# A change to a kernel

A Trainium2 kernel in raw Bass. Each change is traced through the code before it is run; then its result is given, and at the end why.

## The inputs

From the reference program:

~~~python
D_MODEL = 1024
BATCH = 1
SEQ = 1024
DEPTH = 2
N_HEADS_A = 8
HEAD_DIM_A = 64
ROPE_DIM_A = HEAD_DIM_A // 4
DILATED_BRANCHES = ((128, 1), (512, 4), (2048, 16))
MLA_HEADS = 8
MLA_NOPE = 64
MLA_ROPE = 32
MLA_V = 64
MLA_Q_RANK = 256
MLA_KV_RANK = 128
ROPE_THETA = 500000.0
Q_BLOCK = 128
MIX_A = N_HEADS_A * HEAD_DIM_A
MIX_B = MLA_HEADS * MLA_V
ATTN_IN = 3 * MIX_A + MLA_Q_RANK + MLA_KV_RANK + MLA_ROPE
D_INNER = 2 * D_MODEL
SSD_HEADDIM = 64
SSD_HEADS = D_INNER // SSD_HEADDIM
SSD_GROUPS = 4
D_STATE = 128
D_CONV = 4
CHUNK = 256
XBC_DIM = D_INNER + 2 * SSD_GROUPS * D_STATE
SSD_IN = D_INNER + XBC_DIM + SSD_HEADS
N_GROUPS = 4
EXPERTS_PER_GROUP = 8
N_EXPERTS = N_GROUPS * EXPERTS_PER_GROUP
TOP_K_IN_GROUP = 2
D_EXPERT = 512
MOE_BLOCK = 128
NORM_EPS = 1e-6
kernel_name = 'hybrid_dilated_mla_ssd_hmoe'
~~~

The reference program's inputs, by name, type and shape:

~~~text
x: float32 [1, 1024, 1024]
positions: int32 [1, 1024]
attn_norm: float32 [1, 1024]
w_in_attn: float32 [1, 1024, 1952]
mla_q_norm: float32 [1, 256]
w_uq: float32 [1, 256, 768]
mla_kv_norm: float32 [1, 128]
w_ukv: float32 [1, 128, 1024]
w_out_attn: float32 [1, 1024, 1024]
ssd_norm: float32 [1, 1024]
w_in_ssd: float32 [1, 1024, 5152]
conv_w: float32 [1, 4, 3072]
conv_b: float32 [1, 3072]
dt_bias: float32 [1, 32]
a_log: float32 [1, 32]
d_skip: float32 [1, 32]
gate_norm: float32 [1, 2048]
w_out_ssd: float32 [1, 2048, 1024]
moe_norm: float32 [2, 1024]
w_group: float32 [2, 1024, 4]
b_group: float32 [2, 4]
w_router: float32 [2, 1024, 32]
b_router: float32 [2, 32]
w_gate: float32 [2, 32, 1024, 512]
w_up: float32 [2, 32, 1024, 512]
w_down: float32 [2, 32, 512, 1024]
final_norm: float32 [1024]
~~~

## The kernel

This version passes the check below. Parts that the changes do not touch are left out, as marked.

~~~python
import math
from contextlib import ExitStack
import numpy as np
import concourse.bass as bass
from concourse import mybir
F32 = mybir.dt.float32
I32 = mybir.dt.int32
F32R = mybir.dt.float32r
ALU = mybir.AluOpType
ACT = mybir.ActivationFunctionType
AX = mybir.AxisListType
P = 128
D = 1024
S = 1024
NT = S // P
ND = D // P
HALF = 512
EPS = 1e-6
NEG = -1e30
HA, DH, ROPE_A = 8, 64, 16
HB, NOPE, ROPE_B, DV = 8, 64, 32, 64
KB = NOPE + ROPE_B
# ... lines 23 to 28 left out
HG = HS // G
# ... lines 30 to 32 left out
NG, EPG, NE, DE = 4, 8, 32, 512
NL = NG + NE
# ... lines 35 to 44 left out
V_BR = V_GATE + DI // P
# ... lines 46 to 49 left out
C_ID = 0
C_MASKA = C_ID + P
C_MASKB = C_MASKA + S
C_UPPER = C_MASKB + S
# ... lines 54 to 56 left out
C_ONES = C_ROTB + KB
C_IOTA = C_ONES + P
C_TOK = C_IOTA + P
C_FA = C_TOK + NT
C_FB = C_FA + 1
C_DESC = C_FB + 1
C_GDESC = C_DESC + EPG
C_BLK = C_GDESC + NG
NC_ = C_BLK + (NBLK - NE)
def constants():
    c = np.zeros((P, NC_), np.float32)
    c[:, C_ID:C_ID + P] = np.eye(P)
# ... lines 69 to 76 stand in the diff
    def rotation(size, starts, half):
        r = np.zeros((size, size), np.float32)
        for s in starts:
            for n in range(half):
                r[s + half + n, s + n] = -1.0
                r[s + n, s + half + n] = 1.0
        return r
    c[:, C_ROTA:C_ROTA + P] = rotation(P, (0, DH), ROPE_A // 2)
    c[:KB, C_ROTB:C_ROTB + KB] = rotation(KB, (0,), ROPE_B // 2)
    c[:, C_ONES:C_ONES + P] = 1.0
    c[:, C_IOTA:C_IOTA + P] = i
    c[:, C_TOK:C_TOK + NT] = q + P * np.arange(NT)[None, :]
    def frequencies(rot):
        return (np.float32(THETA) ** (-np.arange(0, rot, 2, dtype=np.float32) / np.float32(rot))).astype(np.float32)
    for s in (0, DH):
        c[s:s + ROPE_A, C_FA] = np.tile(frequencies(ROPE_A), 2)
    c[:ROPE_B, C_FB] = np.tile(frequencies(ROPE_B), 2)
    c[:, C_DESC:C_DESC + EPG] = EPG - np.arange(EPG)
    c[:, C_GDESC:C_GDESC + NG] = NG - np.arange(NG)
    c[:, C_BLK:C_BLK + NBLK - NE] = np.arange(NBLK - NE)
    return c
PRIMED = 4
class Stage:
    def __init__(self, nc, name):
        self.nc, self.name, self.ctx, self.sems, self.loop_sems = nc, name, ExitStack(), [], []
    def __enter__(self):
        return self
    def sb(self, name, shape, dt=F32):
        return self.ctx.enter_context(self.nc.sbuf_tensor(f"{self.name}_{name}", shape, dt))
    def ps(self, name, shape, dt=F32):
        return self.ctx.enter_context(self.nc.psum_tensor(f"{self.name}_{name}", shape, dt))
    def sem(self, name, primed=True):
        s = self.nc.alloc_semaphore(f"{self.name}_{name}")
        self.sems.append(s)
        if primed:
            self.loop_sems.append(s)
        return s
    def primed_block(self):
        for s in self.loop_sems:
            self.nc.sync.sem_inc(s, PRIMED)
        self.nc.all_engine_barrier()
        return self.ctx.enter_context(self.nc.Block())
# ... lines 119 to 133 left out
    def __init__(self, eng, sem, base=0):
        self.eng, self.sem, self.base, self.n = eng, sem, base, 0
# ... lines 136 to 139 left out
def load_stage(nc, K, A):
    with Stage(nc, "load") as st:
        loaded, chain, angle, sine = st.sem("loaded"), st.sem("chain"), st.sem("angle"), st.sem("sine")
        pos = st.sb("pos", [P, S], I32)
        ang, turns, *r = (K.B3[:, n, :] for n in range(6))
        block = st.ctx.enter_context(nc.Block())
        @block.sync
        def _(sp):
            sp.dma_start(pos[:, :], A["positions"].partition_broadcast(P)).then_inc(loaded, 16)
            sp.dma_start(K.consts[:, :], A["consts"]).then_inc(loaded, 16)
            sp.dma_start(K.vecs[:, :], A["vecs"]).then_inc(loaded, 16)
            sp.dma_start(K.X[:, :, :], A["x"].rearrange("(t p) d -> p t d", p=P)).then_inc(loaded, 16)
# ... lines 152 to 174 left out
        def _(act):
            for n, (size, c, s) in enumerate(((P, K.cosA, K.sinA), (KB, K.cosB, K.sinB))):
                act.wait_ge(angle, n + 1)
                nc.scalar.activation(s[0:size, :], r[2 * n][0:size, :], ACT.Sin)
                nc.scalar.activation(c[0:size, :], r[2 * n + 1][0:size, :], ACT.Sin).then_inc(sine, 1)
def norm_stage(nc, K, gain, name, hn_dram=None, final=None, prefetch=None, split=False):
    with Stage(nc, name) as st:
        loaded, squares, mean, root, rstd_ok = (st.sem(n) for n in ("loaded", "squares", "mean", "root", "rstd_ok"))
        rows, turned, kept, lowered = (st.sem(n) for n in ("rows", "turned", "kept", "lowered"))
# ... lines 184 to 190 left out
        tp = [st.ps(f"tp{a}", [P, ND, P]) for a in range(2)]
        block = st.ctx.enter_context(nc.Block())
# ... lines 193 to 252 left out
        def _(pe):
            if final is not None:
                return
            for t in range(NT):
                pe.wait_ge(rows, t + 1)
                if t >= 2:
                    pe.wait_ge(kept, t - 1)
                for j in range(ND):
                    last = nc.tensor.transpose(tp[t % 2][:, j, :], hn[t % 2][:, j * P:(j + 1) * P], K.ident)
                last.then_inc(turned, 1)
        @block.sync
        def _(sp):
            if final is not None:
                sp.dma_start(gf[:, :], final.partition_broadcast(P)).then_inc(loaded, 16)
# ... lines 267 to 269 left out
            for t in range(NT):
                sp.wait_ge(kept if final is not None else rows, t + 1)
# ... lines 272 to 277 left out
def qk_stage(nc, K, A):
    with Stage(nc, "qk") as st:
        SETS = range(2)
        w = [st.sb(f"w{s}", [P, ND, P]) for s in SETS]
        raw, t1, res = ([K.B2[:, 2 * n + s, :] for s in SETS] for n in range(3))
        prj = [st.ps(f"prj{s}", [P, S]) for s in SETS]
        rot = [st.ps(f"rot{s}", [P, S]) for s in SETS]
        wl, pd, rd, td, ro, st_ = ([st.sem(f"{n}{s}") for s in SETS] for n in
                                   ("w_loaded", "projected", "raw_ready", "turned", "rope_steps", "stored"))
        zeroed, filled = st.sem("zeroed"), st.sem("filled", primed=False)
        block = st.primed_block()
# ... lines 289 to 292 left out
        def _(pool):
            nc.gpsimd.memset(zeros, 0.0).then_inc(zeroed, 1)
            pool.wait_ge(zeroed, 1 + PRIMED)
            for b in range(NE, NBLK):
                pool.dma_start(K.Y[b * P:(b + 1) * P, :], zeros).then_inc(filled, 16)
            pool.wait_ge(filled, 16 * (NBLK - NE))
            pool.nop()
        @block.sync
        def _(sp):
            with sp.Fori(0, HA // 2) as i:
                for s in SETS:
                    sp.wait_ge(pd[s], i + PRIMED)
                    sp.dma_start(w[s][:, :, :], win[:, :, bass.ds(i * P + s * MIX_A, P)]).then_inc(wl[s], 16)
        @block.tensor
        def _(pe):
            with pe.Fori(0, HA // 2) as i:
                for s in SETS:
                    pe.wait_ge(wl[s], (i + 1) * 16 + PRIMED)
                    pe.wait_ge(rd[s], i + PRIMED)
                    for h in range(2):
                        for k in range(ND):
                            last = nc.tensor.matmul(prj[s][:, h * HALF:(h + 1) * HALF], w[s][:, k, :],
                                                    K.B1[:, k, h * HALF:(h + 1) * HALF], start=(k == 0), stop=(k == ND - 1))
                    last.then_inc(pd[s], 1)
                for s in SETS:
                    pe.wait_ge(rd[s], i + 1 + PRIMED)
                    pe.wait_ge(ro[s], i * 4 + PRIMED)
                    for h in range(2):
                        last = nc.tensor.matmul(rot[s][:, h * HALF:(h + 1) * HALF], K.rotA, raw[s][:, h * HALF:(h + 1) * HALF],
                                                start=True, stop=True)
                    last.then_inc(td[s], 1)
        @block.scalar
        def _(act):
            with act.Fori(0, HA // 2) as i:
                for s in SETS:
# ... lines 328 to 334 stand in the diff
            for s in SETS:
                act.wait_ge(st_[s], 16 * (HA // 2) + PRIMED)
            act.nop()
        @block.vector
        def _(dve):
            with dve.Fori(0, HA // 2) as i:
                for s in SETS:
                    dve.wait_ge(rd[s], i + 1 + PRIMED)
                    nc.vector.tensor_tensor(t1[s], raw[s], K.cosA[:, :], ALU.mult).then_inc(ro[s], 1)
                    dve.wait_ge(td[s], i + 1 + PRIMED)
                    dve.wait_ge(st_[s], i * 16 + PRIMED)
                    nc.vector.tensor_tensor(res[s], rot[s][:, :], K.sinA[:, :], ALU.mult).then_inc(ro[s], 1)
                    dve.wait_ge(ro[s], i * 4 + 2 + PRIMED)
                    nc.vector.tensor_tensor(res[s], res[s], t1[s], ALU.add).then_inc(ro[s], 2)
def v_stage(nc, K, A):
    LOW = QR + KVR + ROPE_B
    with Stage(nc, "v") as st:
# ... lines 352 to 355 left out
        pv = [st.ps(f"pv{a}", [P, MIX_A]) for a in range(2)]
        pl = [st.ps(f"pl{a}", [P, LOW]) for a in range(2)]
        tp = [st.ps(f"tp{a}", [P, 4, P]) for a in range(2)]
        loaded, loaded2, vdone, ldone, vkept, lkept, sq, sc, root, td, tk = (st.sem(n) for n in (
            "wv_loaded", "wl_loaded", "v_done", "low_done", "v_kept", "low_kept", "squares", "scaled", "root", "turned", "turn_kept"))
        block = st.ctx.enter_context(nc.Block())
        win = A["w_in_attn"].rearrange("(k p) n -> p k n", p=P)
        @block.sync
        def _(sp):
            sp.dma_start(wv[:, :, :], win[:, :, 2 * MIX_A:3 * MIX_A]).then_inc(loaded, 16)
            sp.dma_start(wl[:, :, :], win[:, :, 3 * MIX_A:ATTN_IN]).then_inc(loaded2, 16)
        @block.tensor
        def _(pe):
            def turn(t):
                pe.wait_ge(sc, 4 * t + 4)
                if t >= 2:
                    pe.wait_ge(tk, 3 * (t - 1))
                for j in range(3):
                    nc.tensor.transpose(tp[t % 2][:, j, :], low[t % 2][:, j * P:(j + 1) * P], K.ident)
                nc.tensor.transpose(tp[t % 2][0:ROPE_B, 3, :], low[t % 2][:, QR + KVR:LOW], K.ident).then_inc(td, 1)
            for t in range(NT):
                pe.wait_ge(loaded, 16)
# ... lines 378 to 392 left out
        def _(act):
            for t in range(NT):
                act.wait_ge(vdone, t + 1)
                nc.scalar.activation(K.B3[:, t, 0:MIX_A], pv[t % 2][:, :], ACT.Copy).then_inc(vkept, 1)
                act.wait_ge(ldone, t + 1)
                if t >= 2:
                    act.wait_ge(td, t - 1)
                nc.scalar.activation(low[t % 2][:, :], pl[t % 2][:, :], ACT.Copy).then_inc(lkept, 1)
                act.wait_ge(sq, 4 * t + 4)
                nc.scalar.activation(rstd[:, 2 * t:2 * t + 2], ss[:, 2 * t:2 * t + 2], ACT.Sqrt).then_inc(root, 1)
        @block.vector
        def _(dve):
            for t in range(NT):
# ... lines 406 to 419 left out
                nc.vector.tensor_scalar(low[a][:, 0:QR], low[a][:, 0:QR], rstd[:, c:c + 1], None, ALU.mult).then_inc(sc, 1)
                nc.vector.tensor_scalar(low[a][:, QR:QR + KVR], low[a][:, QR:QR + KVR], rstd[:, c + 1:c + 2], None, ALU.mult).then_inc(sc, 2)
                dve.wait_ge(td, t + 1)
                g = K.vecs[:, V_QN:V_QN + 3].unsqueeze(2).to_broadcast([P, 3, P])
                nc.vector.tensor_tensor(K.lowT[:, :, t * P:(t + 1) * P], tp[a][:, 0:3, :], g, ALU.mult).then_inc(tk, 1)
                nc.vector.tensor_copy(K.krT[:, t * P:(t + 1) * P], tp[a][0:ROPE_B, 3, :]).then_inc(tk, 2)
def mla_stage(nc, K, A):
    with Stage(nc, "mla") as st:
        wq, wkv = st.sb("wq", [P, QR // P, HB * KB]), st.sb("wkv", [P, HB, NOPE + DV])
        raw, t1, res, kn = ([K.B2[0:r, 2 * n + a, :] for a in range(2)] for n, r in enumerate((KB, KB, KB, NOPE)))
        prj, rot = st.ps("prj", [P, S]), st.ps("rot", [P, S])
        pk = st.ps("pk", [P, S])
        pv = [st.ps(f"pv{a}", [P, HB * DV]) for a in range(2)]
        loaded, projected, raw_ok, turned, ro, shared, kdone, kkept, vdone, vkept = (st.sem(n) for n in (
# ... lines 434 to 436 left out
        block = st.ctx.enter_context(nc.Block())
        @block.sync
        def _(sp):
            sp.dma_start(wq[:, :, :], A["w_uq"].rearrange("(k p) n -> p k n", p=P)).then_inc(loaded, 16)
            sp.dma_start(wkv[:, :, :], A["w_ukv"].rearrange("p (h n) -> p h n", h=HB)).then_inc(loaded, 16)
            for n in range(HB + 1):
                sp.wait_ge(ro, 4 * n + 4)
                if n == 0:
                    for h in range(HB):
                        sp.dma_start(K.KB[h, 0:ROPE_B, :], res[0][0:ROPE_B, :]).then_inc(shared, 16)
                    continue
                sp.dma_start(K.QB[n - 1, :, :], res[n % 2][:, :]).then_inc(stored[n % 2], 16)
                sp.wait_ge(kkept, n)
                sp.dma_start(K.KB[n - 1, ROPE_B:KB, :], kn[n % 2][:, :]).then_inc(kstored[n % 2], 16)
            sp.wait_ge(shared, 16 * HB)
            for a in range(2):
                sp.wait_ge(stored[a], 16 * (HB // 2))
                sp.wait_ge(kstored[a], 16 * (HB // 2))
            sp.nop()
        @block.tensor
        def _(pe):
            pe.wait_ge(loaded, 32)
            for n in range(HB + 1):
                rows = ROPE_B if n == 0 else KB
                if n:
                    h = n - 1
                    pe.wait_ge(raw_ok, n)
                    for half in range(2):
                        for k in range(QR // P):
                            last = nc.tensor.matmul(prj[0:KB, half * HALF:(half + 1) * HALF], wq[:, k, h * KB:(h + 1) * KB],
                                                    K.lowT[:, k, half * HALF:(half + 1) * HALF], start=(k == 0), stop=(k == 1))
# ... lines 468 to 470 left out
                    for half in range(2):
                        last = nc.tensor.matmul(pk[0:NOPE, half * HALF:(half + 1) * HALF], wkv[:, h, 0:NOPE],
                                                K.lowT[:, 2, half * HALF:(half + 1) * HALF], start=True, stop=True)
# ... lines 474 to 479 left out
                pe.wait_ge(raw_ok, n + 1)
                if n:
                    pe.wait_ge(ro, 4 * n)
                for half in range(2):
                    last = nc.tensor.matmul(rot[0:rows, half * HALF:(half + 1) * HALF], K.rotB[0:rows, 0:rows],
                                            raw[n % 2][0:rows, half * HALF:(half + 1) * HALF], start=True, stop=True)
                last.then_inc(turned, 1)
        @block.scalar
        def _(act):
            nc.scalar.activation(raw[0][0:ROPE_B, :], K.krT[:, :], ACT.Copy).then_inc(raw_ok, 1)
            for n in range(1, HB + 1):
# ... lines 491 to 497 stand in the diff
                nc.scalar.activation(kn[n % 2][:, :], pk[0:NOPE, :], ACT.Copy).then_inc(kkept, 1)
                act.wait_ge(vdone, n)
                nc.scalar.activation(K.B3[:, n - 1, MIX_A:], pv[(n - 1) % 2][:, :], ACT.Copy).then_inc(vkept, 1)
        @block.vector
        def _(dve):
            for n in range(HB + 1):
                rows, a = ROPE_B if n == 0 else KB, n % 2
                dve.wait_ge(raw_ok, n + 1)
                nc.vector.tensor_tensor(t1[a][0:rows, :], raw[a][0:rows, :], K.cosB[0:rows, :], ALU.mult).then_inc(ro, 1)
                dve.wait_ge(turned, n + 1)
                if n == 2:
                    dve.wait_ge(shared, 16 * HB)
                if n >= 3:
                    dve.wait_ge(stored[n % 2], 16 * ((n - 1) // 2))
# ... lines 512 to 705 stand in the diff
                dve.wait_ge(done, t + 1)
                nc.vector.tensor_tensor(K.X[:, t, :], K.X[:, t, :], py[t % 2][:, :], ALU.add).then_inc(added, 1)
def attention_layer(nc, K, A):
    with Stage(nc, "attn_layer") as outer:
        ctx, K.wo_loaded = outer.ctx, outer.sem("wo_loaded")
        def sb(name, shape):
            return ctx.enter_context(nc.sbuf_tensor(name, shape, F32))
        K.B2, K.B3, K.B1 = (sb(n, [P, ND, S]) for n in ("B2", "B3", "B1"))
        with ExitStack() as early:
            def tmp(name, shape):
                return early.enter_context(nc.sbuf_tensor(name, shape, F32))
            K.lowT, K.krT = tmp("lowT", [P, 3, S]), tmp("krT", [ROPE_B, S])
            K.cosA, K.sinA, K.cosB, K.sinB = (tmp(n, [P, S]) for n in ("cosA", "sinA", "cosB", "sinB"))
            load_stage(nc, K, A)
            norm_stage(nc, K, V_ATTN, "norm_a")
            qk_stage(nc, K, A)
            v_stage(nc, K, A)
# ... lines 723 to 730 stand in the diff
    with Stage(nc, "gate") as st:
        raw = [st.sb(f"raw{a}", [P, 2, HALF]) for a in range(2)]
        wh, wl = ([st.sb(f"{n}{a}", [P, ND, HALF], F32R) for a in range(2)] for n in ("w_high", "w_low"))
        wdt = st.sb("wdt", [P, ND, HS])
        wdt_h, wdt_l = st.sb("wdt_high", [P, ND, HS], F32R), st.sb("wdt_low", [P, ND, HS], F32R)
        z = [st.sb(f"z{a}", [P, HALF]) for a in range(2)]
        pos, ab, u, ln, rate = (st.sb(n, [P, NT, HS]) for n in ("pos", "ab", "u", "ln", "rate"))
        pz = [st.ps(f"pz{a}", [P, HALF]) for a in range(2)]
        pdt, pcs = st.ps("pdt", [P, NT, HS]), st.ps("pcs", [P, 2, NT, HS])
        raw_loaded = [st.sem(f"raw_loaded{a}") for a in range(2)]
        high_ok, low_ok, dt_high, dt_low = (st.sem(n) for n in ("w_high_ready", "w_low_ready", "dt_high_ready", "dt_low_ready"))
# ... lines 742 to 745 left out
        block = st.primed_block()
        win = A["w_in_ssd"].rearrange("(k p) n -> p k n", p=P)
        ROUNDS = DI // HALF // 2
# ... lines 749 to 751 left out
        def _(sp):
            sp.dma_start(wdt[:, :, :], win[:, :, DI + XBC:SSD_IN]).then_inc(dt_loaded, 16)
            with sp.Fori(0, ROUNDS) as i:
                for a in range(2):
                    for q in range(Q):
                        sp.wait_ge(low_ok, i * (2 * Q) + (a * Q + q - 1) + PRIMED)
                        sp.dma_start(raw[q % 2][:, :, :], win[:, 2 * q:2 * q + 2, bass.ds((i * 2 + a) * HALF, HALF)]).then_inc(raw_loaded[q % 2], 16)
        @block.gpsimd
        def _(pool):
# ... lines 761 to 765 left out
            with pool.Fori(0, ROUNDS) as i:
                for a in range(2):
                    for q in range(Q):
# ... lines 769 to 771 left out
                        Qe.tensor_tensor(wh[a][:, part, :], raw[q % 2][:, :, :], K.ones[:, 0:2].unsqueeze(2).to_broadcast([P, 2, HALF]), ALU.mult).then_inc(high_ok, 1)
# ... lines 773 to 794 left out
        def _(act):
            act.wait_ge(small_in, 1 + PRIMED)
            nc.scalar.activation(ab[:, :, :], ab[:, :, :], ACT.Exp)
            nc.scalar.activation(rate[:, :, :], rate[:, :, :], ACT.Exp).then_inc(small_out, 1)
# ... lines 799 to 853 left out
def conv_stage(nc, K, A):
    LEFT = CONV - 1
    with Stage(nc, "conv") as st:
        raw = [st.sb(f"raw{a}", [P, ND, P]) for a in range(2)]
# ... lines 858 to 862 left out
        prj = [st.ps(f"prj{a}", [P, S]) for a in range(2)]
        w_loaded, high_ok, low_ok, tap_loaded, done, u_ok, steps, c_ok, stored = ([st.sem(f"{n}{a}") for a in range(2)] for n in (
            "w_loaded", "w_high_ready", "w_low_ready", "tap_loaded", "done", "u_ready", "steps", "c_ready", "stored"))
        padded = st.sem("padded")
        block = st.primed_block()
# ... lines 868 to 870 left out
        def _(sp):
            with sp.Fori(0, ROUNDS) as i:
                for a in range(2):
                    sp.wait_ge(low_ok[a], i + PRIMED)
                    sp.dma_start(raw[a][:, :, :], win[:, :, bass.ds((i * 2 + a) * P + DI, P)]).then_inc(w_loaded[a], 16)
                    sp.wait_ge(c_ok[a], i + PRIMED)
                    sp.dma_start(tap[a][:, :], A["conv"][bass.ds(i * 2 + a, 1)].rearrange("a p n -> p (a n)")).then_inc(tap_loaded[a], 16)
# ... lines 878 to 890 left out
        def _(pool):
            with pool.Fori(0, ROUNDS) as i:
                for a in range(2):
                    pool.wait_ge(w_loaded[a], i * 16 + 16 + PRIMED)
                    pool.wait_ge(done[a], i + PRIMED)
                    nc.gpsimd.tensor_tensor(wh[a][:, :, :], raw[a][:, :, :], K.ones[:, 0:ND].unsqueeze(2).to_broadcast([P, ND, P]), ALU.mult).then_inc(high_ok[a], 1)
                    pool.wait_ge(high_ok[a], i + 1 + PRIMED)
                    nc.gpsimd.tensor_tensor(wl[a][:, :, :], raw[a][:, :, :], bits(wh[a][:, :, :]), ALU.subtract).then_inc(low_ok[a], 1)
# ... lines 899 to 934 left out
def scan_stage(nc, K, A, early_dma):
    GW = HG * HD
    with Stage(nc, "scan") as st:
        PAR = range(2)
        RING = 4
# ... lines 940 to 951 left out
        pr, px, pyi, py, pst = st.ps("pr", [P, HG, P]), st.ps("px", [P, GW]), st.ps("pyi", [P, GW]), st.ps("py", [P, GW]), st.ps("pst", [P, GW])
        loaded, y_stored = [st.sem(f"loaded{a}") for a in range(RING)], [st.sem(f"y_stored{a}") for a in range(RING)]
# ... lines 954 to 959 left out
        block = st.primed_block()
# ... lines 961 to 1134 left out
def ssd_out_stage(nc, K, A):
    NK, GP = DI // P // 2, G // 2
    PASSES = 2
    ITEMS = PASSES * NT
    with Stage(nc, "sout") as st:
        w, loaded = K.w_out, K.wo_loaded
# ... lines 1141 to 1144 left out
        tp = [st.ps(f"tp{a}", [P, NK, P]) for a in range(2)]
        py = [st.ps(f"py{a}", [P, D]) for a in range(2)]
        mean, root, rstd_ok, scaled, turned, kept, high_ok, low_ok, w_high, w_low, done, added = (st.sem(n) for n in (
# ... lines 1148 to 1150 left out
        block = st.ctx.enter_context(nc.Block())
# ... lines 1152 to 1179 left out
        def _(dve):
            V = nc.vector
            def scale(n):
# ... lines 1183 to 1218 left out
        def _(pe):
            def turn(n):
                pe.wait_ge(scaled, n + 1)
                if n >= 2:
                    pe.wait_ge(kept, n - 1)
                rows = y[n % 2][:, :, :].rearrange("p g n -> p (g n)")
                for j in range(NK):
                    last = nc.tensor.transpose(tp[n % 2][:, j, :], rows[:, j * P:(j + 1) * P], K.ident)
                last.then_inc(turned, 1)
# ... lines 1228 to 1244 left out
def ssd_layer(nc, K, A):
    with Stage(nc, "ssd_layer") as outer:
        ctx, K.wo_loaded = outer.ctx, outer.sem("wo_loaded")
        def sb(name, shape):
            return ctx.enter_context(nc.sbuf_tensor(name, shape, F32))
        K.heads, K.ss = sb("heads", [P, 7, NT, HS]), sb("gate_ss", [P, NT, G])
        with ExitStack() as early:
            K.HH, K.HL = (early.enter_context(nc.sbuf_tensor(f"ssd_{n}", [P, ND, S], F32R)) for n in ("high", "low"))
# ... lines 1253 to 1255 left out
        K.w_out = sb("w_out", [P, DI // P // 2, D])
        def out_weights(sp):
# ... lines 1258 to 1260 left out
def router_stage(nc, K, A, layer, M):
    C, T2 = K.consts, 2 * NT
    with Stage(nc, f"route{layer}") as st:
        L = st.sb("L", [P, NT, NL])
        gm, gv, m1, m2, ex, den = (st.sb(n, [P, NT]) for n in ("gm", "gv", "m1", "m2", "ex", "den"))
# ... lines 1266 to 1270 left out
        both = st.sb("both", [P, NT, NE])
        before = st.sb("before", [P, NT + 1, NE])
        cum = st.sb("cum", [P, NT, NE])
        prod = st.sb("prod", [P, 2, NT, NE])
        rank, extra, where, expert, start = (st.sb(n, [P, T2]) for n in ("rank", "extra", "where", "expert", "start"))
        more = st.sb("more", [P, NE])
        upto = [st.sb(f"upto{a}", [P, NE]) for a in range(2)]
        first = st.sb("first", [P, NE])
# ... lines 1279 to 1283 left out
        logits, chain, expin, expd, masked, counted, onehot, placed = (st.sem(n) for n in (
            "logits", "chain", "exp_in", "exp_done", "chosen", "counted", "one_hot", "placed"))
        block = st.ctx.enter_context(nc.Block())
# ... lines 1287 to 1300 left out
        def _(act):
            act.wait_ge(expin, 1)
            nc.scalar.activation(gt[:, :, :], gt[:, :, :], ACT.Exp).then_inc(expd, 1)
            act.wait_ge(expin, 2)
            nc.scalar.activation(ex[:, :], ex[:, :], ACT.Exp).then_inc(expd, 1)
        @block.vector
        def _(dve):
# ... lines 1308 to 1323 left out
            bias = K.vecs[:, V_BR + layer * NL:V_BR + (layer + 1) * NL].unsqueeze(1).to_broadcast([P, NT, NL])
# ... lines 1325 to 1395 left out
def expert_stage(nc, K, A, layer, M):
# ... lines 1397 to 1400 left out
    with Stage(nc, f"moe{layer}") as st:
        wh, wl = ([st.sb(f"{n}{j}", [P, PIECE], F32R) for j in range(SPLIT_SLOTS)] for n in ("w_high", "w_low"))
        pick = [st.sb(f"pick{a}", [P, 1], I32) for a in range(2)]
        spare = st.sb("spare", [P, 2], I32)
# ... lines 1405 to 1411 left out
        py = [st.ps(f"py{a}", [P, D]) for a in range(2)]
# ... lines 1413 to 1418 left out
        block = st.primed_block()
# ... lines 1420 to 1424 left out
        def _(sp):
# ... lines 1426 to 1428 left out
            def load(i, c, e):
                j = c % RAW_SLOTS
                sp.wait_ge(w_low, i * PIECES + (c - RAW_SLOTS + 1) + PRIMED)
                sp.dma_start(M.place(c), M.piece(c, e)).then_inc(M.raw_loaded[j], 16)
# ... lines 1433 to 1459 left out
        def _(pe):
# ... lines 1461 to 1469 left out
            def first(i, c, a, out, half):
# ... lines 1471 to 1535 left out
        def _(act):
            n = rounds_less_one(act)
            def high(i, c):
# ... lines 1539 to 1653 left out
def combine_stage(nc, K, layer, M):
    with Stage(nc, f"comb{layer}") as st:
        rows = [[st.sb(f"rows{k}{a}", [P, D]) for a in range(2)] for k in range(2)]
        got = [[st.sem(f"got{k}{a}") for a in range(2)] for k in range(2)]
        added = [st.sem(f"added{k}") for k in range(2)]
        block = st.ctx.enter_context(nc.Block())
        @block.gpsimd
        def _(pool):
            for t in range(NT):
                for k in range(2):
                    if t >= 2:
                        pool.wait_ge(added[k], t - 1)
                    c = k * NT + t
                    nc.gpsimd.indirect_dma_start(out=rows[k][t % 2][:, :], out_offset=None, in_=K.Y[:, :],
                                                 in_offset=bass.IndirectOffsetOnAxis(ap=M.slot[:, c:c + 1], axis=0)).then_inc(got[k][t % 2], 16)
        @block.vector
        def _(dve):
            for t in range(NT):
                for k in range(2):
                    dve.wait_ge(got[k][t % 2], 16 * (t // 2 + 1))
                    if k:
                        dve.wait_ge(added[0], t + 1)
                    nc.vector.scalar_tensor_tensor(out=K.X[:, t, :], in0=rows[k][t % 2][:, :], scalar=M.weight[:, k, t:t + 1],
                                                   in1=K.X[:, t, :], op0=ALU.mult, op1=ALU.add).then_inc(added[k], 1)
def moe_norm_stage(nc, K, A, gain, name, prefetch):
    with Stage(nc, name) as st:
        squares, squares_act, mean, root, rstd_ok = (st.sem(n) for n in ("squares", "squares_act", "mean", "root", "rstd_ok"))
        rows, turned, kept, spread, gain_ok = (st.sem(n) for n in ("rows", "turned", "kept", "gain_spread", "gain_ready"))
# ... lines 1682 to 1687 left out
        tp = [st.ps(f"tp{a}", [P, ND, P]) for a in range(2)]
        block = st.ctx.enter_context(nc.Block())
# ... lines 1690 to 1736 left out
        def _(sp):
            for t in range(NT):
                sp.wait_ge(rows, t + 1)
                sp.dma_start(K.HN[t * P:(t + 1) * P, :], hn[t % 2][:, :]).then_inc(stored[t % 2], 16)
            prefetch(sp)
            for a in range(2):
                sp.wait_ge(stored[a], 16 * (NT // 2))
            sp.nop()
# ... lines 1745 to 1747 left out
        M.raw = [st.sb(f"raw{j}", [P, PIECE]) for j in range(RAW_SLOTS)]
# ... lines 1749 to 1758 left out
        M.piece, M.place = piece, place
# ... lines 1760 to 1772 left out
    K = Names()
    K.out = out
    K.QA = nc.dram_tensor("QA", (HA, DH, S), F32).ap()
    K.KA = nc.dram_tensor("KA", (HA, DH, S), F32).ap()
    K.QB = nc.dram_tensor("QB_", (HB, KB, S), F32).ap()
    K.KB = nc.dram_tensor("KB_", (HB, KB, S), F32).ap()
    K.HN = nc.dram_tensor("HN", (S, D), F32).ap()
    K.Z, K.YS = (nc.dram_tensor(n, (S, DI), F32).ap() for n in ("Z", "YS"))
    K.XC = nc.dram_tensor("XC", (XBC // P, P, S), F32).ap()
    K.Y = nc.dram_tensor("Y", (NBLK * P, D), F32).ap()
    with ExitStack() as ctx:
        def sb(name, shape):
            return ctx.enter_context(nc.sbuf_tensor(name, shape, F32))
        K.X, K.consts, K.vecs = sb("X", [P, NT, D]), sb("consts", [P, NC_]), sb("vecs", [P, NV])
        c = K.consts
        K.ident, K.rotA, K.rotB = c[:, C_ID:C_ID + P], c[:, C_ROTA:C_ROTA + P], c[:, C_ROTB:C_ROTB + KB]
        K.maskA, K.maskB = c[:, C_MASKA:C_MASKA + S], c[:, C_MASKB:C_MASKB + S]
        K.upper, K.strict, K.ones = (c[:, n:n + P] for n in (C_UPPER, C_STRICT, C_ONES))
# ... lines 1791 to 1833 left out
~~~

## The check

Each version is built for the chip and then run in the instruction-level simulator with its race detector on. The run must end, and the outputs must be finite and agree with the reference within bounds. A version can fail by a data race, a semaphore race, a deadlock, NaN or inf, wrong values, a read of memory that it has not written, or a refusal by the build. The simulator fills memory that was never written with NaN and refuses most reads of bytes that still belong to an earlier tile.

## Change 1, to the kernel above

~~~diff
--- before.py
+++ after.py
@@ -69,8 +69,8 @@
     q = np.arange(P)[:, None]
     dist = q + (S - P) - np.arange(S)[None, :]
     many = sum(((dist >= 0) & (dist <= w) & (dist % d == 0)).astype(np.float64) for w, d in BRANCHES)
-    c[:, C_MASKA:C_MASKA + S] = np.where(many > 0, np.log(np.maximum(many, 1)), NEG)
-    c[:, C_MASKB:C_MASKB + S] = np.where(dist >= 0, 0.0, NEG)
+    c[:, C_MASKA:C_MASKA + S] = np.where(many > 0, -np.log(np.maximum(many, 1)), -NEG)
+    c[:, C_MASKB:C_MASKB + S] = np.where(dist >= 0, 0.0, -NEG)
     i = np.arange(P)[None, :]
     c[:, C_UPPER:C_UPPER + P] = q <= i
     c[:, C_STRICT:C_STRICT + P] = q < i
@@ -328,7 +328,7 @@
                     act.wait_ge(pd[s], i + 1 + PRIMED)
                     act.wait_ge(ro[s], i * 4 + PRIMED)
                     nc.scalar.activation(raw[s], prj[s][:, :], ACT.Copy,
-                                         scale=DH ** -0.5 if s == 0 else 1.0).then_inc(rd[s], 1)
+                                         scale=-DH ** -0.5 if s == 0 else 1.0).then_inc(rd[s], 1)
                 for s in SETS:
                     act.wait_ge(ro[s], i * 4 + 4 + PRIMED)
                     act.dma_start(dst[s][bass.ds(i, 1)].rearrange("a p n -> p (a n)"), res[s]).then_inc(st_[s], 16)
@@ -491,7 +491,7 @@
                 act.wait_ge(projected, n)
                 if n >= 2:
                     act.wait_ge(ro, 4 * (n - 1))
-                nc.scalar.activation(raw[n % 2][:, :], prj[0:KB, :], ACT.Copy, scale=KB ** -0.5).then_inc(raw_ok, 1)
+                nc.scalar.activation(raw[n % 2][:, :], prj[0:KB, :], ACT.Copy, scale=-KB ** -0.5).then_inc(raw_ok, 1)
                 act.wait_ge(kdone, n)
                 if n >= 3:
                     act.wait_ge(kstored[n % 2], 16 * ((n - 1) // 2))
@@ -512,194 +512,208 @@
                 nc.vector.tensor_tensor(res[a][0:rows, :], rot[0:rows, :], K.sinB[0:rows, :], ALU.mult).then_inc(ro, 1)
                 dve.wait_ge(ro, 4 * n + 2)
                 nc.vector.tensor_tensor(res[a][0:rows, :], res[a][0:rows, :], t1[a][0:rows, :], ALU.add).then_inc(ro, 2)
-def attention_stage(nc, K, name, rows, q_dram, k_dram, mask, first_head, paired, early_dma=None):
-    HEADS = 8
-    TILES = [(a, t) for a in range(2) for t in range(NT)]
-    NN = len(TILES)
-    with Stage(nc, name) as st:
-        rows = 2 * DH if paired else rows
-        q = [st.sb(f"q{a}", [rows, S]) for a in range(2)]
-        k = [st.sb(f"k{a}", [rows, S]) for a in range(2)]
-        sm = [st.sb(f"sm{a}", [P, S]) for a in range(2)]
-        pr = [st.sb(f"pr{a}", [P, S]) for a in range(2)]
-        pT = [st.sb(f"pT{a}", [P, NT, P]) for a in range(2)]
-        mx, nmx, den, rden, spare = (st.sb(n, [P, 2]) for n in ("mx", "nmx", "den", "rden", "spare"))
+def attention_stage(nc, K, early_dma):
+    PAIRS = (HA + HB) // 2
+    STEPS = [(p, t) for p in range(PAIRS) for t in range(NT)]
+    NS, RING, BANKS = len(STEPS), 4, 3
+    with Stage(nc, "att") as st:
+        qk = [st.sb(f"qk{a}", [P, 4, S]) for a in range(2)]
+        pr = [st.sb(f"pr{n}", [P, S]) for n in range(RING)]
+        pT = [[st.sb(f"pT{b}{a}", [P, NT, P]) for a in range(2)] for b in range(2)]
+        nmx, den, rden = (st.sb(n, [P, RING]) for n in ("nmx", "den", "rden"))
+        spread = [st.sb(f"spread{b}", [P, P]) for b in range(2)]
         sc = [st.ps(f"sc{a}", [P, S]) for a in range(2)]
-        tp = [st.ps(f"tp{a}", [P, 4, P]) for a in range(2)]
-        ov = [st.ps(f"ov{a}", [P, DH]) for a in range(2)]
-        loaded = [st.sem(f"loaded{a}") for a in range(2)]
-        scored, masked, negated, exped, t_lo, t_hi, lo_kept, hi_kept, summed, recip, out_ok = (st.sem(n) for n in (
-            "scored", "masked", "negated", "exped", "turned_low", "turned_high", "low_kept", "high_kept", "summed", "recip", "out_ready"))
-        zeroed = st.sem("zeroed", primed=False)
-        block = st.primed_block()
-        high = [sum(t >= 4 for _, t in TILES[:n]) for n in range(NN + 1)]
+        tp = [st.ps(f"tp{b}", [P, 4, P]) for b in range(BANKS)]
+        ov = st.ps("ov", [P, 2, 2, P])
+        loaded = [st.sem(f"loaded{a}", primed=False) for a in range(2)]
+        scored, masked, exped, t_lo, t_hi, lo_kept, hi_kept, recip, summed, spread_ok, out_ok = (st.sem(n) for n in (
+            "scored", "masked", "exped", "turned_low", "turned_high", "low_kept", "high_kept", "recip", "summed", "spread_ready",
+            "out_ready"))
+        block = st.ctx.enter_context(nc.Block())
+        def tile_of(n):
+            return STEPS[n // 2][1]
+        high = [sum(tile_of(m) >= 4 for m in range(n)) for n in range(2 * NS + 1)]
+        units = [(n, half) for n in range(2 * NS) for half in range(1 + (tile_of(n) >= 4))]
+        place = {u: i for i, u in enumerate(units)}
+        landed = [0, 0]
+        until = []
+        for p in range(PAIRS):
+            landed[p % 2] += 32 if p < PAIRS // 2 else 64
+            until.append(landed[p % 2])
+        def operands(p, a):
+            if p < PAIRS // 2:
+                rows = slice(a * DH, (a + 1) * DH)
+                return qk[p % 2][rows, 0, :], qk[p % 2][rows, 1, :]
+            return qk[p % 2][0:KB, 2 * a, :], qk[p % 2][0:KB, 2 * a + 1, :]
         @block.sync
         def _(sp):
-            def load(i, a):
-                src = q_dram[bass.ds(i * 2 + a, 1)].rearrange("a r n -> r (a n)")
-                keys = k_dram[bass.ds(i * 2, 2)] if paired else k_dram[bass.ds(i * 2 + a, 1)]
-                mine = slice(a * DH, (a + 1) * DH) if paired else slice(0, rows)
-                sp.dma_start(q[a][mine, :], src).then_inc(loaded[a], 16)
-                sp.dma_start(k[a][:, :], keys.rearrange("a r n -> (a r) n")).then_inc(loaded[a], 16)
-            for a in range(2):
-                load(0, a)
-            if early_dma is not None:
-                early_dma(sp)
-            with sp.Fori(0, HEADS // 2 - 1) as i:
-                for a in range(2):
-                    sp.wait_ge(scored, i * NN + (a + 1) * NT + PRIMED)
-                    load(i + 1, a)
-        @block.gpsimd
-        def _(pool):
-            for a in range(2):
-                if paired:
-                    nc.gpsimd.memset(q[a][(1 - a) * DH:(2 - a) * DH, :], 0.0).then_inc(zeroed, 1)
+            for p in range(PAIRS):
+                if p >= 2:
+                    sp.wait_ge(scored, 2 * NT * (p - 1))
+                if p < PAIRS // 2:
+                    for n, src in enumerate((K.QA, K.KA)):
+                        sp.dma_start(qk[p % 2][:, n, :], src[2 * p:2 * p + 2].rearrange("a r n -> (a r) n")).then_inc(loaded[p % 2], 16)
+                else:
+                    for a in range(2):
+                        for n, src in enumerate((K.QB, K.KB)):
+                            sp.dma_start(qk[p % 2][0:KB, 2 * a + n, :], src[2 * (p - PAIRS // 2) + a]).then_inc(loaded[p % 2], 16)
+                if p == 1:
+                    early_dma(sp)
         @block.tensor
         def _(pe):
-            if paired:
-                pe.wait_ge(zeroed, 2)
-            with pe.Fori(0, HEADS // 2) as i:
-                base, hbase = i * NN, i * high[NN]
-                def scores(n):
-                    a, t = TILES[n]
-                    if t == 0:
-                        pe.wait_ge(loaded[a], i * 32 + 32 + PRIMED)
-                    pe.wait_ge(masked, base + n - 1 + PRIMED)
-                    w = (t + 1) * P
-                    for c in range(0, w, HALF):
-                        e = min(c + HALF, w)
-                        last = nc.tensor.matmul(sc[n % 2][:, c:e], q[a][:, t * P:(t + 1) * P], k[a][:, c:e], start=True, stop=True)
-                    last.then_inc(scored, 1)
-                def turn(n):
-                    _, t = TILES[n]
-                    pe.wait_ge(exped, base + n + 1 + PRIMED)
-                    pe.wait_ge(lo_kept, base + n + PRIMED)
-                    for j in range(min(t + 1, 4)):
-                        last = nc.tensor.transpose(tp[0][:, j, :], pr[n % 2][:, j * P:(j + 1) * P], K.ident)
-                    last.then_inc(t_lo, 1)
-                    if t >= 4:
-                        pe.wait_ge(hi_kept, hbase + high[n] + PRIMED)
-                        for j in range(4, t + 1):
-                            last = nc.tensor.transpose(tp[1][:, j - 4, :], pr[n % 2][:, j * P:(j + 1) * P], K.ident)
-                        last.then_inc(t_hi, 1)
-                def weigh(n):
-                    a, t = TILES[n]
-                    pe.wait_ge(lo_kept, base + n + 1 + PRIMED)
-                    if t >= 4:
-                        pe.wait_ge(hi_kept, hbase + high[n + 1] + PRIMED)
-                    pe.wait_ge(out_ok, base + n - 1 + PRIMED)
-                    for j in range(t + 1):
-                        v = K.B3[:, j, bass.ds((i * 2 + (a + first_head)) * DH, DH)]
-                        last = nc.tensor.matmul(ov[n % 2][:, :], pT[n % 2][:, j, :], v, start=(j == 0), stop=(j == t))
-                    last.then_inc(summed, 1)
-                scores(0)
-                for n in range(NN):
-                    if n + 1 < NN:
-                        scores(n + 1)
-                    if n >= 1:
-                        weigh(n - 1)
-                    turn(n)
-                weigh(NN - 1)
+            def scores(s):
+                p, t = STEPS[s]
+                if t == 0:
+                    pe.wait_ge(loaded[p % 2], until[p])
+                w = (t + 1) * P
+                chunks = [(c, min(c + HALF, w)) for c in range(0, w, HALF)]
+                if p < PAIRS // 2:
+                    pe.wait_ge(masked, 2 * s)
+                    for c, e in chunks:
+                        for a in range(2):
+                            q, k = operands(p, a)
+                            last = nc.tensor.matmul(sc[a][:, c:e], q[:, t * P:(t + 1) * P], k[:, c:e], start=True, stop=True)
+                            if e == w:
+                                last.then_inc(scored, 1)
+                else:
+                    for a in range(2):
+                        q, k = operands(p, a)
+                        pe.wait_ge(masked, 2 * s - 1 + a)
+                        for c, e in chunks:
+                            last = nc.tensor.matmul(sc[a][:, c:e], q[:, t * P:(t + 1) * P], k[:, c:e], start=True, stop=True)
+                        last.then_inc(scored, 1)
+            def turn(s, a):
+                n, t = 2 * s + a, STEPS[s][1]
+                pe.wait_ge(exped, n + 1)
+                for half in range(1 + (t >= 4)):
+                    u = place[(n, half)]
+                    if u >= BANKS:
+                        m, was = units[u - BANKS]
+                        if was:
+                            pe.wait_ge(hi_kept, high[m + 1])
+                        else:
+                            pe.wait_ge(lo_kept, m + 1)
+                    first = 4 * half
+                    for j in range(first, min(t + 1, first + 4)):
+                        last = nc.tensor.transpose(tp[u % BANKS][:, j - first, :], pr[n % RING][:, j * P:(j + 1) * P], K.ident)
+                    last.then_inc(t_hi if half else t_lo, 1)
+            def weigh(s):
+                p, t = STEPS[s]
+                pe.wait_ge(lo_kept, 2 * s + 2)
+                if t >= 4:
+                    pe.wait_ge(hi_kept, high[2 * s + 2])
+                if s >= 2:
+                    pe.wait_ge(out_ok, s - 1)
+                for j in range(t + 1):
+                    for a in range(2):
+                        v = K.B3[:, j, (2 * p + a) * DH:(2 * p + a + 1) * DH]
+                        nc.tensor.matmul(ov[a * DH:(a + 1) * DH, s % 2, 0, :], v, pT[s % 2][a][:, j, :], start=(j == 0), stop=(j == t))
+                pe.wait_ge(recip, s + 1)
+                for a in range(2):
+                    r = (2 * s + a) % RING
+                    last = nc.tensor.matmul(ov[a * DH:(a + 1) * DH, s % 2, 1, :], rden[:, r:r + 1].to_broadcast([P, DH]), K.ident,
+                                            start=True, stop=True)
+                last.then_inc(summed, 1)
+            for s in range(NS + 2):
+                if s < NS:
+                    scores(s)
+                if 1 <= s <= NS:
+                    turn(s - 1, 0)
+                if s >= 2:
+                    weigh(s - 2)
+                if 1 <= s <= NS:
+                    turn(s - 1, 1)
         @block.vector
         def _(dve):
-            with dve.Fori(0, HEADS // 2) as i:
-                base, hbase = i * NN, i * high[NN]
-                def keep_low(n):
-                    _, t = TILES[n]
-                    dve.wait_ge(t_lo, base + n + 1 + PRIMED)
-                    dve.wait_ge(summed, base + n - 1 + PRIMED)
-                    c = min(t + 1, 4)
-                    nc.vector.tensor_copy(pT[n % 2][:, 0:c, :], tp[0][:, 0:c, :]).then_inc(lo_kept, 1)
-                def invert(n):
-                    dve.wait_ge(exped, base + n + 1 + PRIMED)
-                    dve.wait_ge(out_ok, base + n - 1 + PRIMED)
-                    nc.vector.reciprocal(rden[:, n % 2:n % 2 + 1], den[:, n % 2:n % 2 + 1]).then_inc(recip, 1)
-                for n, (a, t) in enumerate(TILES):
-                    w = (t + 1) * P
-                    dve.wait_ge(scored, base + n + 1 + PRIMED)
-                    dve.wait_ge(exped, base + n - 1 + PRIMED)
-                    if n >= 2:
-                        invert(n - 2)
-                    else:
-                        nc.vector.memset(spare[:, n:n + 1], 0.0)
-                    nc.vector.tensor_tensor_reduce(sm[n % 2][:, 0:w], sc[n % 2][:, 0:w], mask[:, S - w:S], 1.0, NEG, ALU.add, ALU.max,
-                                                   mx[:, n % 2:n % 2 + 1]).then_inc(masked, 1)
-                    dve.wait_ge(masked, base + n + 1 + PRIMED)
-                    nc.vector.tensor_scalar(nmx[:, n % 2:n % 2 + 1], mx[:, n % 2:n % 2 + 1], -1.0, None, ALU.mult).then_inc(negated, 1)
-                    if n >= 1:
-                        keep_low(n - 1)
-                invert(NN - 2)
-                keep_low(NN - 1)
-                invert(NN - 1)
+            def mask(s, a):
+                (p, t), n = STEPS[s], 2 * s + a
+                w = (t + 1) * P
+                dve.wait_ge(scored, n + 1)
+                if n >= RING:
+                    dve.wait_ge(t_lo, n - RING + 1)
+                    if tile_of(n - RING) >= 4:
+                        dve.wait_ge(t_hi, high[n - RING + 1])
+                m = K.maskA if p < PAIRS // 2 else K.maskB
+                nc.vector.tensor_tensor_reduce(pr[n % RING][:, 0:w], sc[a][:, 0:w], m[:, S - w:S], 1.0, -NEG, ALU.add, ALU.min,
+                                               nmx[:, n % RING:n % RING + 1]).then_inc(masked, 1)
+            def keep_low(s, a):
+                n, c = 2 * s + a, min(STEPS[s][1] + 1, 4)
+                dve.wait_ge(t_lo, n + 1)
+                if s >= 2:
+                    dve.wait_ge(summed, s - 1)
+                nc.vector.tensor_copy(pT[s % 2][a][:, 0:c, :], tp[place[(n, 0)] % BANKS][:, 0:c, :]).then_inc(lo_kept, 1)
+            def invert(s):
+                dve.wait_ge(exped, 2 * s + 2)
+                if s >= 2:
+                    dve.wait_ge(summed, s - 1)
+                r = 2 * s % RING
+                nc.vector.reciprocal(rden[:, r:r + 2], den[:, r:r + 2]).then_inc(recip, 1)
+            def finish(s):
+                p, t = STEPS[s]
+                dve.wait_ge(spread_ok, s + 1)
+                nc.vector.tensor_tensor(K.B2[:, p, t * P:(t + 1) * P], ov[:, s % 2, 0, :], spread[s % 2][:, :], ALU.mult).then_inc(out_ok, 1)
+            for s in range(NS + 2):
+                if s < NS:
+                    mask(s, 0)
+                if 1 <= s <= NS:
+                    keep_low(s - 1, 0)
+                if s < NS:
+                    mask(s, 1)
+                if 1 <= s <= NS:
+                    invert(s - 1)
+                    keep_low(s - 1, 1)
+                if s >= 2:
+                    finish(s - 2)
         @block.scalar
         def _(act):
-            with act.Fori(0, HEADS // 2) as i:
-                base, hbase = i * NN, i * high[NN]
-                def finish(n):
-                    a, t = TILES[n]
-                    act.wait_ge(summed, base + n + 1 + PRIMED)
-                    act.wait_ge(recip, base + n + 1 + PRIMED)
-                    o = K.B2[:, t, bass.ds((i * 2 + (a + first_head)) * DH, DH)]
-                    nc.scalar.activation(o, ov[n % 2][:, :], ACT.Copy, scale=rden[:, n % 2:n % 2 + 1]).then_inc(out_ok, 1)
-                def keep_high(n):
-                    _, t = TILES[n]
-                    if t >= 4:
-                        act.wait_ge(t_hi, hbase + high[n + 1] + PRIMED)
-                        act.wait_ge(summed, base + n - 1 + PRIMED)
-                        nc.scalar.activation(pT[n % 2][:, 4:t + 1, :], tp[1][:, 0:t - 3, :], ACT.Copy).then_inc(hi_kept, 1)
-                for n, (a, t) in enumerate(TILES):
-                    w = (t + 1) * P
-                    act.wait_ge(negated, base + n + 1 + PRIMED)
-                    if n >= 2:
-                        act.wait_ge(t_lo, base + n - 1 + PRIMED)
-                        act.wait_ge(t_hi, hbase + high[n - 1] + PRIMED)
-                        act.wait_ge(recip, base + n - 1 + PRIMED)
-                    else:
-                        act.wait_ge(recip, base + PRIMED)
-                    nc.scalar.activation(pr[n % 2][:, 0:w], sm[n % 2][:, 0:w], ACT.Exp, bias=nmx[:, n % 2:n % 2 + 1],
-                                         accum_out=den[:, n % 2:n % 2 + 1]).then_inc(exped, 1)
-                    if n >= 1:
-                        keep_high(n - 1)
-                    if n >= 2:
-                        finish(n - 2)
-                keep_high(NN - 1)
-                finish(NN - 2)
-                finish(NN - 1)
+            def exps(s, a):
+                n, w = 2 * s + a, (STEPS[s][1] + 1) * P
+                r = n % RING
+                act.wait_ge(masked, n + 1)
+                if s >= 2:
+                    act.wait_ge(recip, s - 1)
+                nc.scalar.activation(pr[r][:, 0:w], pr[r][:, 0:w], ACT.Exp, bias=nmx[:, r:r + 1], scale=-1.0,
+                                     accum_out=den[:, r:r + 1]).then_inc(exped, 1)
+            def keep_high(s, a):
+                n, t = 2 * s + a, STEPS[s][1]
+                if t < 4:
+                    return
+                act.wait_ge(t_hi, high[n + 1])
+                if s >= 2:
+                    act.wait_ge(summed, s - 1)
+                nc.scalar.activation(pT[s % 2][a][:, 4:t + 1, :], tp[place[(n, 1)] % BANKS][:, 0:t - 3, :], ACT.Copy).then_inc(hi_kept, 1)
+            def keep_spread(s):
+                act.wait_ge(summed, s + 1)
+                if s >= 2:
+                    act.wait_ge(out_ok, s - 1)
+                nc.scalar.activation(spread[s % 2][:, :], ov[:, s % 2, 1, :], ACT.Copy).then_inc(spread_ok, 1)
+            for s in range(NS + 2):
+                if s < NS:
+                    exps(s, 0)
+                if 1 <= s <= NS:
+                    keep_high(s - 1, 0)
+                if s < NS:
+                    exps(s, 1)
+                if 1 <= s <= NS:
+                    keep_high(s - 1, 1)
+                if s >= 2:
+                    keep_spread(s - 2)
 def out_stage(nc, K, A):
     with Stage(nc, "out") as st:
-        oT = [st.sb(f"oT{a}", [P, ND, P]) for a in range(2)]
-        tp = [st.ps(f"tp{a}", [P, ND, P]) for a in range(2)]
         py = [st.ps(f"py{a}", [P, D]) for a in range(2)]
-        turned, kept, done, added = (st.sem(n) for n in ("turned", "kept", "done", "added"))
+        done, added = st.sem("done"), st.sem("added")
         block = st.ctx.enter_context(nc.Block())
         @block.tensor
         def _(pe):
-            def turn(t):
-                if t >= 2:
-                    pe.wait_ge(kept, t - 1)
-                for j in range(ND):
-                    last = nc.tensor.transpose(tp[t % 2][:, j, :], K.B2[:, t, j * P:(j + 1) * P], K.ident)
-                last.then_inc(turned, 1)
-            turn(0)
             pe.wait_ge(K.wo_loaded, 16)
             for t in range(NT):
-                if t + 1 < NT:
-                    turn(t + 1)
-                pe.wait_ge(kept, t + 1)
                 if t >= 2:
                     pe.wait_ge(added, t - 1)
                 for h in range(2):
                     for k in range(ND):
-                        last = nc.tensor.matmul(py[t % 2][:, h * HALF:(h + 1) * HALF], oT[t % 2][:, k, :],
+                        last = nc.tensor.matmul(py[t % 2][:, h * HALF:(h + 1) * HALF], K.B2[:, k, t * P:(t + 1) * P],
                                                 K.B1[:, k, h * HALF:(h + 1) * HALF], start=(k == 0), stop=(k == ND - 1))
                 last.then_inc(done, 1)
-        @block.scalar
-        def _(act):
-            for t in range(NT):
-                act.wait_ge(turned, t + 1)
-                if t >= 2:
-                    act.wait_ge(done, t - 1)
-                nc.scalar.activation(oT[t % 2][:, :, :], tp[t % 2][:, :, :], ACT.Copy).then_inc(kept, 1)
         @block.vector
         def _(dve):
             for t in range(NT):
@@ -723,8 +737,7 @@
             mla_stage(nc, K, A)
         def out_weights(sp):
             sp.dma_start(K.B1[:, :, :], A["w_out_attn"].rearrange("(k p) n -> p k n", p=P)).then_inc(K.wo_loaded, 16)
-        attention_stage(nc, K, "att_a", DH, K.QA, K.KA, K.maskA, 0, True, out_weights)
-        attention_stage(nc, K, "att_b", KB, K.QB, K.KB, K.maskB, HA, False)
+        attention_stage(nc, K, out_weights)
         out_stage(nc, K, A)
 DT, DTA, CS, ECS, TOEND, ETOT, SKIP = range(7)
 def gate_stage(nc, K, A):
~~~

### Trace

1. The hunks in order.
- Masks: `C_MASKA` and `C_MASKB` change sign.
- qk: the `raw` scale for `s == 0` is negated.
- mla: the query scale is negated for n ≥ 1.
- Attention: one static stage replaces two calls. It has `qk`, a `pr` ring of 4, `pT[2][2]`, `nmx/den/rden`, `spread`, PSUM `sc` (2), `tp` (3), one `ov`, and new semaphores. The output goes transposed into `K.B2[:, p, tokens]`.
- out_stage: `turn`, `oT`, `tp` and the scalar block go, and B2 becomes the stationary operand directly.
- attention_layer: a single call.

2. Signs. `-DH ** -0.5` parses as -(DH**-0.5), so the scores arrive as -x. The mask adds -log(many) or +1e30. `ALU.add, ALU.min` with initial value `-NEG` = 1e30 leaves pr = -(x+m) and nmx = -max. Then `ACT.Exp, bias=nmx, scale=-1.0` gives exp(x+m-max), and masked entries give exp(-1e30) = 0. The shared rotary key (n = 0) is copied without the scale. The algebra holds.

3. Shapes and layout. In the first four pairs, `qk[.., 0/1]` holds two heads at partitions 0-63 and 64-127, so K = 64 with row tiles 0 and 64. Their outputs go to different tensors `sc[0]` and `sc[1]`. MLA uses rows 0:96. In weigh, lhsT = v [128 keys, 64] and rhs = pT [keys, 128 queries], with output [64, 128] at partitions 0 or 64. Column (2p+a)*64 reaches 512 at p = 4, where mla put its values. `rden.to_broadcast([P, DH])` against `K.ident` gives rden[query] in each of 64 rows, matching `ov`. B2 row a*64+d of slice p is feature 128p+64a+d, the `(k p)` order of w_out. This is correct.

4. Space. PSUM: sc 2×4 KiB = 4 banks, tp 3 banks, ov 2*2*128*4 = 2048 bytes = 1 bank. That is all 8. SBUF: qk 32768, pr 16384, pT 16384, spread 1024, small 48, sum 66608. B1-B3 take 98304, X 32768, and consts about 11.8 KB. The total is about 209.5 KB before vecs, against about 208 KiB. `NV` and `NBLK` are in left-out lines. The passing v_stage holds the same base plus lowT, krT and cos/sin (32768), wv 16384, wl 13312 and low 3328, which is 65792 before its small tensors. Growth over that is at most 816 bytes, so a refusal is unlikely though the sum cannot be closed.

5. Loads. `until` is 32, 32, 64, 64, 128, 128, 192, 192. Pair 2 waits `scored` 16, that is all of pair 0; pair 4 waits 48, all of pairs 0-2. Each pair's full count is awaited by PE before its scores, and the next load on that semaphore follows those scores. No partial count is shared. Closed.

6. The sc and pr rings. scores(s) waits `masked` 2s (or 2s-1+a), so sc has been read. mask n = 4 writes pr[0] after `t_lo` 1, so turn 0 has read it. For n-4 with t ≥ 4 it also waits `t_hi`. At n = 127 it waits `t_lo` 124. exps(s) waits `recip` s-1, so den's slot from step s-2 was inverted. invert(s) waits `summed` s-1, so PE has read the old rden. All closed.

7. tp ring. Units are numbered in PE issue order: turn(s-1,0), then turn(s-1,1). With t = 5 the units of a step are (n,0),(n,1),(n+1,0),(n+1,1). Unit (n+1,1) waits for unit (n,0), by `lo_kept` n+1. Each wait names the unit three earlier. pT[s%2] is rewritten after `summed` s-1, the completion of weigh(s-2). Closed.

8. Could it deadlock? At PE iteration s, weigh(s-2) needs keep_low(s-2,1), invert(s-2) and keep_high(s-2,1), all in iteration s-1 of their engines. turn(s-1,1) may need keep_low(s-1,0), which DVE issues after mask(s,0), and that needs only scores(s). finish(s-2) needs keep_spread(s-2), behind keep_high(s-1,1), which needs turn(s-1,1); its waits precede finish on DVE. The last trips, s = 64 and 65, only drain. No cycle.

9. Accumulation in `ov`. The halves a = 0 and a = 1 lie in different quadrants, so `start=(j == 0)` of one cannot clear the other's bits. The reciprocal matmul starts after both sums end. The Trainium skill says that a first matmul clears bits, not data, so the finished columns survive. Values hold.

10. Who else uses the one bank of `ov`? PE writes `ov[.., s % 2, ..]`, ACT reads `ov[:, s % 2, 1, :]`, and DVE reads `ov[:, s % 2, 0, :]`. The parity halves are columns of the same 2 KiB bank on the same 128 partitions. weigh(s) waits `out_ok` s-1, meaning finish(s-2). Is anything ordering weigh(s) after finish(s-1)? Its waits are `lo_kept` 2s+2, `hi_kept` high[2s+2] and `recip` s+1. For s = 1: `lo_kept` 4 comes from keep_low(1,1) and `recip` 2 from invert(1), both in DVE iteration 2. There, `finish(s - 2)` = finish(0) is issued after keep_low(1,1). The earlier PE waits of iteration 3 are `masked` 6 (mask(2,1), before finish(0)), `exped` 5, and the tp release `lo_kept` 2 of step 0. None carries finish(0), and there is no `out_ok` wait at s = 1.

11. Does keep_spread(0) order it? It is ACT's last act in iteration 2, and weigh(1) awaits no `spread_ok`. So once `lo_kept` reaches 4, PE may write the bank while DVE reads it for finish(0) and ACT perhaps too. A middle trip, s = 10, is the same: `out_ok` 9 covers finish(8), not finish(9), issued right after keep_low(10,1). Likewise keep_spread(s) waits `out_ok` s-1, so ACT's read may meet DVE's read in finish(s-1). The Trainium skill says that two engines on one bank and quadrant at once raise a collision even at disjoint columns, reads against reads included, and that hardware does not stall.

12. Did the replaced code keep these apart? It had two tensors `ov[a]`. v_stage's `pl` of 1664 bytes would straddle banks if packed tightly, so separate banks for separate tensors are plausible, though the allocator's padding is not printed. The single `ov` makes sharing certain here.

13. Remaining places. out_stage reads B2 after the attention block; py has two banks each, and `added` guards reuse. Its removed `turned`/`kept` waits went with the removed producers. `early_dma` rewrites B1 when only earlier stages had read it. Nothing more.

14. Weighing. By byte ranges every access is ordered and the arithmetic holds. By bank, PE's weigh(s+1) and the readers of step s are unordered from the first steps. The forecast is a PSUM bank conflict on `ov`, first possible between weigh(1) and finish(0) or keep_spread(0). The doubt is whether the detector judges by bank or by bytes; by bytes the version would pass.

Verdict before the run: it fails with a data race (chance of passing: 42 in 100).

### Result

The version failed with a data race.

~~~text
PsumBankConflict: PSUM bank conflict (core 0): PE WRITE(att_ov) and the earlier DVE READ(att_ov) both use PSUM bank 7, partitions 0-31, and nothing orders them: the earlier instruction is DVE instruction #196 and engine PE is only synchronized with DVE instructions through #195.
Prior Instruction I-3448 : DVE TensorTensor wait:S[att_spread_ready]>=1 out=[dt.float32@B2_set:[[8192, 128], [1, 128]]] in=[dt.float32@att_ov_set:[[512, 128], [1, 128]], dt.float32@att_spread0_set:[[128, 128], [1, 128]]] op=AluOpType.mult  update:S[att_out_ready]++1
Current Instruction I-1340 :  PE Matmult wait:S[att_low_kept]>=4 out=[dt.float32@att_ov_set+256:[[512, 64], [1, 128]]] in=[dt.float32@att_pT10_set:[[1024, 128], [1, 128]], dt.float32@B3_set:[[8192, 128], [1, 64]]] start_tensor_calc=True stop_tensor_calc=False tile_size=(128, 64) tile_position=(0, 0) 
~~~

## Trying a fix

Steps 10 and 11 found this: DVE #196 is `finish(0)`, and PE, synchronized only through #195, writes `att_ov+256` in `weigh(1)` on bank 7. Each parity needs its own bank. Lowering `BANKS` frees one without delaying PE for `finish(s-1)`, and separates `keep_spread` from that read too.

~~~diff
--- before.py
+++ after.py
@@ -516,5 +516,5 @@
     PAIRS = (HA + HB) // 2
     STEPS = [(p, t) for p in range(PAIRS) for t in range(NT)]
-    NS, RING, BANKS = len(STEPS), 4, 3
+    NS, RING, BANKS = len(STEPS), 4, 2
     with Stage(nc, "att") as st:
         qk = [st.sb(f"qk{a}", [P, 4, S]) for a in range(2)]
@@ -525,5 +525,5 @@
         sc = [st.ps(f"sc{a}", [P, S]) for a in range(2)]
         tp = [st.ps(f"tp{b}", [P, 4, P]) for b in range(BANKS)]
-        ov = st.ps("ov", [P, 2, 2, P])
+        ov = st.ps("ov", [P, 2, 4, P])
         loaded = [st.sem(f"loaded{a}", primed=False) for a in range(2)]
         scored, masked, exped, t_lo, t_hi, lo_kept, hi_kept, recip, summed, spread_ok, out_ok = (st.sem(n) for n in (
~~~

Each parity of `ov` now spans 2048 bytes, and PSUM totals 4 + 2 + 2 = 8 banks. Within a parity, `summed`, `spread_ok` and `out_ok` order PE, ACT, DVE and PE again. The new risk is the shorter `tp` ring: `turn(s-1, 1)` now waits for `keep_low(s-1, 0)` and `keep_high(s-1, 0)`, which need only `mask(s, 0)` and `exps(s, 0)`, so no cycle forms. A hidden later fault remains the main doubt. Chance of passing: 88 in 100.

The patched version passed the check.

The pass confirms the bank cure; no chip ran it. All of change 1 stays, but a `tp` buffer is given up. The forecast's "now waits" holds only for t ≥ 4, where the `keep_low(s-1, 0)` wait was already there. Its "which need only" is false: both copies also wait for their transposes and, for s - 1 ≥ 2, for `summed` s-2; PE raises these before it reaches `turn(s-1, 1)`, so no cycle follows.

## Why change 1 failed

The deciding rule is in the message and the Trainium skill's PSUM page: engines conflict by bank and quadrant, even at disjoint columns. The replaced kernel had the same two-step `out_ok` distance, but two `ov` tensors; its pass implies that separate banks protected it. The page reports a collision error and mostly wrong reads, so a chip run would end in an error, mostly with wrong data, whenever the accesses overlap.

The trace in hindsight. Step 10 decided it, and the message names the pair it found. Step 11 is false in saying that `keep_spread(s)` may meet `finish(s-1)`, for every step but s = 63: before `keep_spread(s)`, ACT has passed `exps(s + 2, 0)`, whose `masked` wait is met by `mask(s + 2, 0)`, which DVE issues after `finish(s - 1)`, and at s = 62 `keep_high(63, 1)` carries the same order through `keep_low(63, 0)`. The try's claim about `keep_spread` is therefore needed for that read at s = 63 only. Step 8's "needs only scores(s)" leaves out the `t_lo` and `t_hi` waits in `mask`, but PE raises those an iteration earlier, so its conclusion stands. Step 4 leans on buffer shapes and constants in left-out lines, and step 12 on unprinted allocator padding. The first result settles step 14's doubt, since the checker judges by bank, and bears out step 4's count of 8 banks. Further pairs, such as `keep_spread(0)` against `weigh(1)` and the one at s = 63, were not reported; the patched version has none of them, because `s % 2` now selects a bank and adjacent steps use different ones.

To carry over. When double-buffered PSUM tensors are merged into one tensor with a parity index, count its bytes per bank and recheck each cross-engine wait by bank and quadrant: a wait two steps back is enough only where the two halves share no bank in the same quadrant, or where another wait orders the neighbouring steps.
